# A change to a kernel

A Trainium2 kernel in Tile for eight cores. Each change is traced through the code before it is run; then its result is given, and at the end why.

## The inputs

From the reference program:

~~~python
D_MODEL = 1024
BATCH = 1
SEQ = 256
DEPTH = 2
CHUNK = 64
Q_BLOCK = 128
D_FF = 2816
NORM_EPS = 1e-6
A_HEADS = 4
A_QK_DIM = 64
A_V_DIM = 2 * A_QK_DIM
A_WIDTH = A_HEADS * A_V_DIM
A_COLS = 3 * A_WIDTH
B_HEAD_DIM = 64
B_WIDTH = D_MODEL - A_WIDTH
B_HEADS = B_WIDTH // B_HEAD_DIM
B_DECAY_RANK = 64
B_A_RANK = 64
B_GATE_RANK = 128
B_VRES_RANK = 32
B_LN_EPS = 64e-5
B_COLS = 3 * B_WIDTH + B_DECAY_RANK + B_A_RANK + B_GATE_RANK
B_SPLITS = [B_WIDTH, 2 * B_WIDTH, 3 * B_WIDTH, 3 * B_WIDTH + B_DECAY_RANK,
            3 * B_WIDTH + B_DECAY_RANK + B_A_RANK]
EVEN_IN = A_COLS + B_COLS
C_HEADS = 4
C_QK_DIM = D_MODEL // C_HEADS
C_V_DIM = 2 * C_QK_DIM
C_QK_WIDTH = C_HEADS * C_QK_DIM
C_V_WIDTH = C_HEADS * C_V_DIM
ODD_IN = 2 * C_QK_WIDTH + 2 * C_V_WIDTH
N_EVEN = (DEPTH + 1) // 2
N_ODD = DEPTH // 2
kernel_name = 'hybrid_diffattn_rwkv7_retention_macaron'
~~~

The reference program's inputs, by name, type and shape, before any split over the cores:

~~~text
x: bfloat16 [1, 256, 1024]
norms: bfloat16 [2, 6, 1024]
ffn_wgu: bfloat16 [2, 2, 1024, 5632]
ffn_wd: bfloat16 [2, 2, 2816, 1024]
even_w_in: bfloat16 [1, 1024, 3328]
even_w_out: bfloat16 [1, 1024, 1024]
diff_lam: bfloat16 [1, 4, 64]
diff_subln: bfloat16 [1, 128]
rwkv_mu: bfloat16 [1, 1792]
rwkv_vec: bfloat16 [1, 7, 512]
rwkv_w_up: bfloat16 [1, 64, 512]
rwkv_a_up: bfloat16 [1, 64, 512]
rwkv_g_up: bfloat16 [1, 128, 512]
rwkv_v0: bfloat16 [0, 512]
rwkv_v_down: bfloat16 [0, 512, 32]
rwkv_v_up: bfloat16 [0, 32, 512]
odd_w_in: bfloat16 [1, 1024, 6144]
odd_w_out: bfloat16 [1, 2048, 1024]
~~~

## The kernel

This version passes the check below.

~~~python
import math
import numpy as np
import ml_dtypes
import concourse.bass as bass
import concourse.tile as tile
from concourse import mybir
BF = mybir.dt.bfloat16
F32 = mybir.dt.float32
I32 = mybir.dt.int32
A = mybir.AluOpType
AF = mybir.ActivationFunctionType
NR = 8
SEQ = 256
D = 1024
T = 128
KT = 8
FF = 352
FSZ = (128, 128, 96)
EXPH = math.exp(-0.5)
def input_shard_spec():
    ax = ("core_a", "core_b", "hbm")
    return {
        "ffn_wd": (None, None, ax, None),
        "odd_w_out": (None, ax, None),
        "rwkv_w_up": (None, None, ax),
        "rwkv_a_up": (None, None, ax),
        "rwkv_g_up": (None, None, ax),
        "rwkv_vec": (None, None, ax),
    }
def _shared_consts():
    p = np.arange(128)
    ident = np.eye(128, dtype=np.float32)
    ones = np.ones((128, 128), np.float32)
    cent = np.zeros((128, 64), np.float32)
    cent[:64] = np.eye(64) - 1.0 / 64
    strict_u = (p[:, None] < p[None, :]).astype(np.float32)
    incl_u = (p[:, None] <= p[None, :]).astype(np.float32)
    strict_l = strict_u.T
    blk16 = (p[:, None] // 16 == p[None, :] // 16).astype(np.float32)
    parts = [ident, ones, cent, strict_u, incl_u, strict_l, strict_u * blk16, strict_l * blk16]
    parts.append(strict_l * (1 - blk16))
    return np.concatenate(parts, axis=1).astype(ml_dtypes.bfloat16)
def _core_consts():
    out = np.zeros((NR, 128, 640), np.float32)
    i = np.arange(SEQ, dtype=np.float64)
    dist = np.abs(i[:, None] - i[None, :])
    allowed = (i[None, :] // 64) <= (i[:, None] // 64)
    for c in range(NR):
        h = c // 2
        slope = 2.0 ** (-8.0 / 4 * (h + 1))
        bias = np.where(allowed, -slope * dist, -1.0e30)
        out[c, :, 0:128] = bias[0:128, 0:128]
        out[c, :, 128:384] = bias[128:256, :]
        g = 1.0 - 2.0 ** (-5.0 - h)
        dm = np.where(allowed, np.exp(math.log(g) * dist), 0.0) / 16.0
        out[c, :, 384:512] = dm[0:128, 0:128].T
        out[c, :, 512:640] = dm[128:256, 0:128].T
    return out
MANUAL = {mybir.EngineType.PE, mybir.EngineType.Activation, mybir.EngineType.DVE}
class Conductor:
    def __init__(self):
        self.streams, self.events, self.pe = [], {}, 0.0
    def add(self, gen, ready):
        self.streams.append([gen, ready, None])
    def run(self):
        while self.streams:
            best = None
            for s in self.streams:
                if s[2] is not None:
                    if s[2] not in self.events:
                        continue
                    s[1] = max(s[1], self.events[s[2]])
                    s[2] = None
                key = (max(s[1], self.pe), s[1])
                if best is None or key < best[0]:
                    best = (key, s)
            s = best[1]
            try:
                r = next(s[0])
            except StopIteration:
                self.streams.remove(s)
                continue
            if r[0] == "wait":
                s[2] = r[1]
            elif r[0] == "set":
                self.events[r[1]] = s[1] + r[2]
            elif r[0] == "spawn":
                self.add(r[1], s[1])
            else:
                start = max(s[1], self.pe)
                self.pe = start + r[0]
                s[1] = self.pe + r[1]
class K:
    def __init__(self, tc, ins, outs):
        self.tc, self.nc, self.ins, self.outs = tc, tc.nc, ins, outs
    def wt(self, H, shape, dt, tag, bufs=1):
        return self.work.tile(shape, dt, tag=f"{tag}{H}", name=f"{tag}{H}", bufs=bufs)
    def pmm(self, H, dt=F32):
        return self.ps.tile([128, 512 if dt is F32 else 1024], dt, tag=f"mm{H}", name=f"mm{H}", bufs=2)
    def pst(self, H, dt=F32):
        return self.ps.tile([128, 512 if dt is F32 else 1024], dt, tag=f"st{H}", name=f"st{H}", bufs=1)
    def pat(self, H, dt=F32):
        return self.ps.tile([128, 512 if dt is F32 else 1024], dt, tag=f"at{H}", name=f"at{H}", bufs=1)
    def rsq(self, H, src, parts, n, scale, eps, tag):
        nc = self.nc
        ln = self.wt(H, [128, n], F32, tag + "l")[0:parts, :]
        out = self.wt(H, [128, n], F32, tag + "o")[0:parts, :]
        if eps is None:
            nc.scalar.activation(ln, src, AF.Ln, scale=scale)
        else:
            nc.scalar.activation(ln, src, AF.Ln, scale=scale, bias=eps[0:parts, :])
        nc.scalar.activation(out, ln, AF.Exp, scale=-0.5)
        return out
    def sigm(self, out, src, tmp, nbias=None, scale=-1.0):
        nc = self.nc
        if nbias is None:
            nc.scalar.activation(tmp, src, AF.Exp, scale=scale)
        else:
            nc.scalar.activation(tmp, src, AF.Exp, scale=scale, bias=nbias)
        n = tmp.shape[0]
        nc.scalar.activation(tmp, tmp, AF.Ln, bias=self.one1[0:n, :])
        nc.scalar.activation(out, tmp, AF.Exp, scale=-1.0)
    def wdma(self, out, in_):
        i = self.nc.sync.dma_start(out=out, in_=in_)
        if self.paced is not None:
            if len(self.paced) >= 3:
                self.tc.add_manual_dep(
                    i.ins, self.paced[-3].ins.name,
                    mybir.DependencyInfo(mybir.DependencyClass.Sync, mybir.DependencyReason.DATA),
                    reason="pace weight loads")
            self.paced.append(i)
    def load_all(self):
        nc, ins, W, C = self.nc, self.ins, self.wp, self.cp
        shared = nc.inline_tensor(_shared_consts(), name="shared_consts")
        percore = nc.inline_tensor(_core_consts(), name="core_consts")
        xa = [self.work.tile([128, D], BF, tag="big", name=f"xin{H}", bufs=4) for H in range(2)]
        sc = C.tile([128, 1088], BF, name="sc")
        nrow = C.tile([96, 128], BF, name="nrow")
        xo = C.tile([32, D], BF, name="xo")
        nc.sync.dma_start(out=xa[0][:], in_=ins["x"][0, 0:128, :])
        nc.scalar.dma_start(out=sc[:, 0:256], in_=shared[:, 0:256])
        nc.scalar.dma_start(out=nrow[:], in_=ins["norms"].rearrange("l i (k p) -> (l i k) p", p=128))
        nc.scalar.dma_start(out=xa[1][:], in_=ins["x"][0, 128:256, :])
        pid = nc.sync.partition_id()
        h = pid // 2
        m = pid % 2
        self.wgu, self.wd = {}, {}
        self.paced = None
        def ffn_gu(l, i, split):
            wg = W.tile([128, KT, 2 * FF], BF, tag="wgu", name=f"wgu{l}{i}", bufs=2)
            src = ins["ffn_wgu"]
            for k0 in range(0, KT, split):
                s = src[l, i, k0 * 128:(k0 + split) * 128, :].rearrange("(k p) (g c) -> p k g c", p=128, g=2)
                for g in range(2):
                    self.wdma(out=wg[:, k0:k0 + split, g * FF:(g + 1) * FF],
                                      in_=s[:, :, g, bass.ds(pid * FF, FF)])
            self.wgu[l, i] = wg
        def ffn_d(l, i):
            wd = W.tile([128, 3, D], BF, tag="wd", name=f"wd{l}{i}", bufs=2)
            s = ins["ffn_wd"]
            for j in range(2):
                self.wdma(out=wd[:, j, :], in_=s[l, i, j * 128:(j + 1) * 128, :])
            self.wdma(out=wd[0:96, 2, :], in_=s[l, i, 256:352, :])
            self.wd[l, i] = wd
        ffn_gu(0, 0, 2)
        for H in range(2):
            self.wdma(out=xo[16 * H:16 * H + 16, :], in_=ins["x"][0, bass.ds(pid * 16 + 128 * H, 16), :])
        ffn_d(0, 0)
        self.paced = []
        self.wdma(out=sc[:, 256:1088], in_=shared[:, 256:1088])
        self.xin, self.xo = xa, xo
        self.ident = sc[:, 0:128]
        self.ones = sc[:, 128:256]
        self.cent = sc[0:64, 256:320]
        self.su_iu = sc[:, 320:576]
        self.sl = sc[:, 576:704]
        self.su_sl16 = sc[:, 704:960]
        self.sl16 = sc[:, 832:960]
        self.off16 = sc[:, 960:1088]
        we = W.tile([128, KT, 1024], BF, tag="win", name="we")
        src = ins["even_w_in"]
        cols = [(384, 1536 + pid * 64, 64), (448, 2048 + pid * 64, 64), (512, 2560 + pid * 64, 64), (576, None, 256),
                (0, h * 128, 128), (128, 512 + h * 128, 128), (256, 1024 + pid * 64, 64),
                (320, 1024 + h * 128 + (1 - m) * 64, 64)]
        for dst, off, n in cols:
            s = src[0, :, 3072:3328] if off is None else src[0, :, bass.ds(off, n)]
            self.wdma(out=we[:, :, dst:dst + n], in_=s.rearrange("(k p) c -> p k c", p=128))
        self.we = we
        prow = C.tile([32, 128], BF, name="prow")
        nc.gpsimd.memset(prow[:], 0.0)
        mu = ins["rwkv_mu"]
        q = nc.sync
        self.wdma(out=prow[0:1, 0:64], in_=mu[0:1, bass.ds(pid * 64, 64)])
        self.wdma(out=prow[0:1, 64:128], in_=mu[0:1, bass.ds(512 + pid * 64, 64)])
        self.wdma(out=prow[1:2, 0:64], in_=mu[0:1, bass.ds(1024 + pid * 64, 64)])
        self.wdma(out=prow[1:2, 64:128], in_=mu[0:1, 1536:1600])
        self.wdma(out=prow[2:3, 0:64], in_=mu[0:1, 1600:1664])
        self.wdma(out=prow[3:4, :], in_=mu[0:1, 1664:1792])
        self.wdma(out=prow[4:11, 0:64], in_=ins["rwkv_vec"][0, :, :])
        self.wdma(out=prow[11:12, 0:64], in_=ins["diff_subln"][0:1, bass.ds(m * 64, 64)])
        wup = C.tile([128, 64], BF, name="wup")
        aup = C.tile([64, 64], BF, name="aup")
        gup = C.tile([128, 64], BF, name="gup")
        self.wdma(out=wup[64:128, :], in_=ins["rwkv_w_up"][0])
        self.wdma(out=aup[:], in_=ins["rwkv_a_up"][0])
        self.wdma(out=gup[:], in_=ins["rwkv_g_up"][0])
        self.wup, self.aup, self.gup = wup, aup, gup
        pc = C.tile([128, 640], F32, name="pc")
        self.wdma(out=pc[:], in_=percore[bass.ds(pid, 1), :, :].rearrange("o p c -> p (o c)"))
        self.biasA, self.biasB = pc[:, 0:128], pc[:, 128:384]
        self.dmask = [pc[:, 384:512], pc[:, 512:640]]
        lamr = C.tile([1, 256], BF, name="lamr")
        self.wdma(out=lamr[:], in_=ins["diff_lam"][0].rearrange("(o a) b -> o (a b)", o=1))
        self.nrow, self.prow, self.lamr = nrow, prow, lamr
        woe = W.tile([128, D], BF, name="woe")
        self.wdma(out=woe[0:64, :], in_=ins["even_w_out"][0, bass.ds(pid * 64, 64), :])
        self.wdma(out=woe[64:128, :], in_=ins["even_w_out"][0, bass.ds(512 + pid * 64, 64), :])
        self.woe = woe
        ffn_gu(0, 1, 2)
        ffn_d(0, 1)
        ffn_gu(1, 0, 2)
        ffn_d(1, 0)
        woo = W.tile([128, 2, D], BF, name="woo")
        self.wdma(out=woo[:], in_=ins["odd_w_out"][0].rearrange("(j p) c -> p j c", p=128))
        self.woo = woo
        wo = W.tile([128, KT, 1024], BF, tag="win", name="wo")
        src = ins["odd_w_in"]
        for dst, off in ((0, h * 256), (256, 1024 + h * 256), (512, 2048 + pid * 256), (768, 4096 + pid * 256)):
            self.wdma(out=wo[:, :, dst:dst + 256],
                              in_=src[0, :, bass.ds(off, 256)].rearrange("(k p) c -> p k c", p=128))
        self.wo = wo
        ffn_gu(1, 1, 2)
        ffn_d(1, 1)
    def prep_small(self):
        nc, C, W = self.nc, self.cp, self.work
        pt = self.pst(0, BF)
        nc.tensor.transpose(pt[:, 0:96], self.nrow[:], self.ident[0:96, 0:96])
        g = C.tile([128, 2, 6, KT], F32, name="g")
        nc.vector.tensor_copy(g[:].rearrange("p l i k -> p (l i k)"), pt[:, 0:96])
        for i in (1, 5):
            nc.vector.tensor_scalar(g[:, :, i, :], g[:, :, i, :], 0.5, None, A.mult)
        self.g = g
    def prep_x(self):
        nc, C = self.nc, self.cp
        ptx = self.pst(1, BF)
        for k in range(KT):
            nc.tensor.transpose(ptx[:, k * 32:(k + 1) * 32], self.xo[:, k * 128:(k + 1) * 128], self.ident[0:32, 0:32])
        self.x = []
        for H in range(2):
            x = C.tile([128, KT, 16], F32, name=f"x{H}")
            nc.vector.tensor_copy(x[:], ptx[:, 0:256].rearrange("p (k t) -> p k t", k=KT)[:, :, H * 16:H * 16 + 16])
            self.x.append(x)
    def prep_even(self):
        nc, C, W = self.nc, self.cp, self.work
        pt = self.pat(1, BF)
        nc.tensor.transpose(pt[:, 0:32], self.prow[:], self.ident[0:32, 0:32])
        pv = C.tile([128, 32], F32, name="pv")
        nc.vector.tensor_copy(pv[:], pt[:, 0:32])
        one_m = C.tile([128, 4], F32, name="one_m")
        nc.vector.tensor_scalar(one_m[:], pv[:, 0:4], -1.0, 1.0, A.mult, A.add)
        self.mu, self.one_m = pv, one_m
        v = lambda i: pv[0:64, 4 + i:5 + i]
        hw = C.tile([64, 4], F32, name="hw")
        nc.vector.tensor_scalar(hw[:, 0:1], v(0), -1.0, None, A.mult)
        nc.vector.tensor_scalar(hw[:, 1:2], v(1), -1.0, None, A.mult)
        nc.vector.tensor_scalar(hw[:, 2:3], v(3), -1.0, 1.0, A.mult, A.add)
        self.w0n, self.a0n, self.kaq = (hw[:, i:i + 1] for i in range(3))
        self.kk_g, self.ka, self.rk_g, self.lnw, self.lnb = v(2), v(3), v(4), v(5), v(6)
        sl = C.tile([64, 1], F32, name="sl")
        nc.vector.tensor_scalar(sl[:], pv[0:64, 11:12], 0.8, None, A.mult)
        self.subln = sl[:]
        lp = C.tile([1, 2, 64], F32, name="lp")
        lr = self.lamr[:].rearrange("o (a b) -> o a b", a=4)
        nc.vector.tensor_mul(lp[:, 0, :], lr[:, 0, :], lr[:, 1, :])
        nc.vector.tensor_mul(lp[:, 1, :], lr[:, 2, :], lr[:, 3, :])
        ls = C.tile([1, 2], F32, name="ls")
        nc.vector.reduce_sum(ls[:], lp[:], axis=mybir.AxisListType.X)
        nc.scalar.activation(ls[:], ls[:], AF.Exp)
        lam = C.tile([1, 1], F32, name="lam")
        nc.vector.scalar_tensor_tensor(lam[:], ls[:, 1:2], -1.0, ls[:, 0:1], A.mult, A.add)
        nc.vector.tensor_scalar(lam[:], lam[:], -1.0, -0.2, A.mult, A.add)
        onef = C.tile([1, 128], F32, name="onef")
        nc.vector.memset(onef[:], 1.0)
        pl = self.pat(1)
        nc.tensor.matmul(pl[:, 0:1], lhsT=onef[:], rhs=lam[:], start=True, stop=True)
        nlam = C.tile([128, 1], F32, name="nlam")
        nc.vector.tensor_copy(nlam[:], pl[:, 0:1])
        self.nlam = nlam[:]
        self.zerof = C.tile([64, 128], F32, name="zerof")
        nc.vector.memset(self.zerof[:], 0.0)
    def first_h(self, H):
        nc = self.nc
        x = self.xin[H]
        sq = self.work.tile([128, D], BF, tag="junk", name="fsq")
        ss = self.wt(H, [128, 1], F32, "fss")
        nc.scalar.activation(sq[:], x[:], AF.Square, accum_out=ss[:])
        rs = self.rsq(H, ss[:], 128, 1, 1.0 / D, self.eps6, "fr")
        dg = self.wt(H, [128, 128], BF, "fdg")
        nc.vector.tensor_scalar(dg[:], self.ident[:], rs, None, A.mult)
        hT = self.work.tile([128, KT, T], BF, tag="big", name="fh", bufs=4)
        for hb in range(2):
            pt = self.pmm(H)
            for k in range(4):
                nc.tensor.matmul(pt[:, k * 128:(k + 1) * 128], lhsT=x[:, (4 * hb + k) * 128:(4 * hb + k + 1) * 128],
                                 rhs=dg[:], start=True, stop=True)
            if hb == 0:
                g0 = self.g[:, 0, 0, 0:4].unsqueeze(2).to_broadcast([128, 4, T])
                nc.vector.tensor_tensor(hT[:, 0:4, :], pt[:].rearrange("p (k t) -> p k t", k=4), g0, A.mult)
            else:
                for k in range(4, 8):
                    nc.scalar.mul(hT[:, k, :], pt[:, (k - 4) * 128:(k - 3) * 128], self.g[:, 0, 0, k:k + 1])
        yield (600, 1200)
        return lambda k: hT[:, k, :]
    def mmk(self, out, w, c0, n, h):
        for k in range(KT):
            self.nc.tensor.matmul(out, lhsT=w[:, k, c0:c0 + n], rhs=h(k), start=(k == 0), stop=(k == KT - 1))
    def out_proj(self, H, lhs_list, rhs_list, extra=None):
        nc = self.nc
        n = 128 + (16 if extra is not None else 0)
        part = self.part.tile([128, NR, n], BF, tag=f"part{n}", name="part", bufs=2 if n == 128 else 1)
        for hb in range(2):
            ps = self.pmm(H)
            for mi in range(4):
                mt = hb * 4 + mi
                for j, (wt, rt) in enumerate(zip(lhs_list, rhs_list)):
                    nc.tensor.matmul(ps[:, mi * 128:(mi + 1) * 128], lhsT=wt[:, mt * 128:(mt + 1) * 128], rhs=rt,
                                     start=(j == 0), stop=(j == len(lhs_list) - 1))
            o = part[:, :, hb * 64:(hb + 1) * 64].rearrange("p s (m t) -> p m s t", m=4)
            i = ps[:].rearrange("p (m s t) -> p m s t", m=4, s=NR)
            if hb == 0:
                nc.scalar.copy(o, i)
            else:
                nc.vector.tensor_copy(o, i)
            if hb == 0:
                yield (256 * len(lhs_list), 0)
        if extra is not None:
            nc.vector.tensor_copy(part[:, :, 128:144], extra)
        return part
    def exchange_rs(self, key, part, n=128):
        cc = self.cc
        land = self.lands[key]
        lv = land[:].rearrange("p (r f) -> p r f", r=NR)
        sem = self.sems.pop(0)
        inc = cc.remote_dma_broadcast_einops(lv, part[:], remote_sem=sem, rearrange="R p S f -> S p R f")
        cc.wait_inc(sem, inc, acquire=[land[:]])
        return lv
    def exchange_ag(self, key, src, n):
        cc = self.cc
        land = self.lands[key]
        lv = land[:].rearrange("p (r f) -> p r f", r=NR)
        sem = self.sems.pop(0)
        inc = cc.remote_dma_broadcast_einops(lv, src, remote_sem=sem, repeat="R p f -> S p R f")
        cc.wait_inc(sem, inc, acquire=[land[:]])
        return lv
    def colsum(self, H, sq):
        nc = self.nc
        ps = self.pat(H)
        for k in range(KT):
            nc.tensor.matmul(ps[:, 0:16], lhsT=self.ones[:], rhs=sq[:, k, :], start=(k == 0), stop=(k == KT - 1))
        return ps[:, 0:16]
    def reduce_norm(self, H, lv, gi, gnext, key):
        nc = self.nc
        f = self.pst(H)
        for r in range(NR):
            nc.tensor.matmul(f[:, 0:128], lhsT=self.ident[:], rhs=lv[:, r, 0:128], start=(r == 0), stop=(r == NR - 1))
        fv = f[:, 0:128].rearrange("p (k t) -> p k t", k=KT)
        sq = self.wt(H, [128, KT, 16], BF, "sq")
        nc.scalar.activation(sq[:], fv, AF.Square)
        yield (540, 550)
        ss = self.colsum(H, sq)
        fg = self.wt(H, [128, KT, 16], F32, "fg")
        gb = self.g[:, gi[0], gi[1], :].unsqueeze(2).to_broadcast([128, KT, 16])
        nc.vector.tensor_tensor(fg[:], fv, gb, A.mult)
        rs = self.rsq(H, ss, 128, 16, 1.0 / D, self.eps6, "r1")
        rb = rs.unsqueeze(1).to_broadcast([128, KT, 16])
        nc.vector.tensor_tensor(fg[:], fg[:], rb, A.mult)
        x = self.x[H]
        nc.vector.tensor_tensor(x[:], x[:], fg[:], A.add)
        if gnext is None:
            yield (200, 1300)
            return None
        sq2 = self.wt(H, [128, KT, 16], BF, "sq2")
        nc.scalar.activation(sq2[:], x[:], AF.Square)
        yield (200, 1700)
        ss2 = self.colsum(H, sq2)
        xg = self.wt(H, [128, KT, 16], F32, "xg")
        gb2 = self.g[:, gnext[0], gnext[1], :].unsqueeze(2).to_broadcast([128, KT, 16])
        nc.vector.tensor_tensor(xg[:], x[:], gb2, A.mult)
        rs2 = self.rsq(H, ss2, 128, 16, 1.0 / D, self.eps6, "r2")
        hs = self.wt(H, [128, KT, 16], BF, "hs")
        nc.vector.tensor_tensor(hs[:], xg[:], rs2.unsqueeze(1).to_broadcast([128, KT, 16]), A.mult)
        lv = self.exchange_ag(("a",) + key + (H,), hs[:].rearrange("p k t -> p (k t)"), 128)
        hv = lv.rearrange("p r (k t) -> p r k t", k=KT)
        if gnext[1] == 2:
            hc = self.work.tile([128, KT, NR, 16], BF, tag="big", name="hc", bufs=4)
            nc.vector.tensor_copy(hc[:], lv.rearrange("p r (k t) -> p k r t", k=KT))
            self.hc[H] = lambda k: hc[:, k, :, :].rearrange("p r t -> p (r t)")
        yield (200, 900 + 1700)
        return lambda k: hv[:, :, k, :]
    def ffn(self, l, i, h, H):
        nc = self.nc
        wg, wd = self.wgu[l, i], self.wd[l, i]
        act = self.wt(H, [128, 3, T], BF, "act")
        s = self.wt(H, [128, 3, T], F32, "fs")
        pg = self.pmm(H)
        pu = self.pmm(H)
        G = pg[:, 0:384].rearrange("p (j t) -> p j t", j=3)
        U = pu[:, 0:384].rearrange("p (j t) -> p j t", j=3)
        for j, sz in enumerate(FSZ):
            self.mmk(G[0:sz, j, :], wg, j * 128, sz, h)
            self.sigm(s[0:sz, j, :], G[0:sz, j, :], s[0:sz, j, :])
            nc.vector.tensor_tensor(s[0:sz, j, :], s[0:sz, j, :], G[0:sz, j, :], A.mult)
            yield (520, 0)
        for j, sz in enumerate(FSZ):
            self.mmk(U[0:sz, j, :], wg, FF + j * 128, sz, h)
            nc.vector.tensor_tensor(act[0:sz, j, :], s[0:sz, j, :], U[0:sz, j, :], A.mult)
            yield (520, 0 if j < 2 else 500)
        part = yield from self.out_proj(H, [wd[0:sz, j, :] for j, sz in enumerate(FSZ)],
                                        [act[0:sz, j, :] for j, sz in enumerate(FSZ)])
        lv = self.exchange_rs(("r", l, 2 * i, H), part)
        yield (770, 2300)
        return lv
    def even_a(self, H, h):
        nc, W, E = self.nc, self.work, self.ep
        we = self.we
        qk = E.tile([128, 2, T], BF, name=f"qk{H}")
        ps = self.pat(H)
        self.mmk(ps[:, 0:128], we, 0, 128, h)
        self.mmk(ps[:, 128:256], we, 128, 128, h)
        for k in range(KT):
            nc.tensor.matmul(ps[:, 256:384], lhsT=self.hc[H](k), rhs=we[:, k, 256:384], start=(k == 0), stop=(k == KT - 1))
        nc.scalar.copy(qk[:].rearrange("p a t -> p (a t)"), ps[:, 0:256])
        v = E.tile([128, 128], BF, name=f"va{H}")
        nc.scalar.copy(v[:], ps[:, 256:384])
        self.kT[H], self.vA[H] = qk[:, 1, :], v
        yield (1600, 500)
        if H == 0:
            yield ("set", "qk0", 0)
        else:
            yield ("wait", "qk0")
        nk = H + 1
        bias = self.biasA if H == 0 else self.biasB
        es, cs = [], []
        pscs = self.pat(H)
        for mp in range(2):
            psc = pscs[:, mp * 256:mp * 256 + 256]
            for kb in range(nk):
                nc.tensor.matmul(psc[:, kb * 128:(kb + 1) * 128], lhsT=qk[64 * mp:64 * mp + 64, 0, :],
                                 rhs=self.kT[kb][64 * mp:64 * mp + 64, :], start=True, stop=True)
            s = self.wt(H, [128, 256], F32, "s")[:, 0:nk * 128]
            nc.vector.scalar_tensor_tensor(s, psc[:, 0:nk * 128], 0.125, bias, A.mult, A.add)
            mx = self.wt(H, [128, 1], F32, "mx")
            nc.vector.reduce_max(mx[:], s, axis=mybir.AxisListType.X)
            nmx = self.wt(H, [128, 1], F32, "nmx")
            nc.vector.tensor_scalar(nmx[:], mx[:], -1.0, None, A.mult)
            e = self.wt(H, [128, 256], F32, f"e{mp}")[:, 0:nk * 128]
            sm = self.wt(H, [128, 1], F32, f"sm{mp}")
            nc.scalar.activation(e, s, AF.Exp, bias=nmx[:], accum_out=sm[:])
            rc = self.wt(H, [128, 1], F32, f"rc{mp}")
            nc.vector.reciprocal(rc[:], sm[:])
            es.append(e)
            cs.append(rc)
        yield (64 * 2 * nk, 4000)
        nc.vector.tensor_scalar(cs[1][:], cs[1][:], self.nlam, None, A.mult)
        t = self.wt(H, [128, 256], F32, "s")[:, 0:nk * 128]
        nc.vector.tensor_scalar(t, es[1], cs[1][:], None, A.mult)
        p = self.wt(H, [128, 256], BF, "pp")[:, 0:nk * 128]
        nc.vector.scalar_tensor_tensor(p, es[0], cs[0][:], t, A.mult, A.add)
        ptp = self.pat(H, BF)
        for kb in range(nk):
            nc.tensor.transpose(ptp[:, kb * 128:(kb + 1) * 128], p[:, kb * 128:(kb + 1) * 128], self.ident[:])
        pT = self.wt(H, [128, 256], BF, "pT")[:, 0:nk * 128]
        nc.scalar.copy(pT, ptp[:, 0:nk * 128])
        yield (64 * nk, 600)
        po = self.pat(H)
        for kb in range(nk):
            nc.tensor.matmul(po[:, 0:128], lhsT=pT[:, kb * 128:(kb + 1) * 128], rhs=self.vA[kb][:],
                             start=(kb == 0), stop=(kb == nk - 1))
        sq = self.wt(H, [128, 128], BF, "asq")
        ss = self.wt(H, [128, 1], F32, "ass")
        nc.scalar.activation(sq[:], po[:, 0:128], AF.Square, accum_out=ss[:])
        oa = self.wt(H, [128, 64], BF, "oa")
        nc.scalar.copy(oa[:], po[:, 0:64])
        rs = self.rsq(H, ss[:], 128, 1, 1.0 / 128, self.eps6, "ar")
        dg = self.wt(H, [128, 128], BF, "dg")
        nc.vector.tensor_scalar(dg[:], self.ident[:], rs, None, A.mult)
        yield (64 * nk, 2000)
        pr = self.pat(H)
        nc.tensor.matmul(pr[0:64, 0:128], lhsT=oa[:], rhs=dg[:], start=True, stop=True)
        nc.vector.tensor_scalar(self.mixT[H][0:64, :], pr[0:64, 0:128], self.subln, None, A.mult)
        yield (64, 300)
        yield ("set", ("A", H), 0)
    def even_b(self, H, h):
        nc, E = self.nc, self.ep
        we = self.we
        ct = EXPH
        zt = {}
        if H == 0:
            self.zprev = {}
        else:
            yield ("wait", "z0")
        tiles = ((384, 128), (512, 128), (640, 64), (704, 128))
        f32 = lambda tag: self.wt(H, [64, T], F32, tag)
        def zproj(t):
            c0, n = tiles[t]
            ps = self.pmm(H)
            self.mmk(ps[0:n, 0:128], we, c0, n, h)
            zb = E.tile([128, 1 + T], F32, name=f"zb{H}{t}")
            if H == 0:
                nc.vector.memset(zb[:, 0:1], 0.0)
                self.zprev[t] = zb
            else:
                nc.vector.tensor_copy(zb[0:n, 0:1], self.zprev[t][0:n, T:T + 1])
            nc.scalar.copy(zb[0:n, 1:T + 1], ps[0:n, 0:128])
            za = self.wt(H, [128, T], F32, "za", 4)
            nc.vector.tensor_scalar(za[0:n, :], ps[0:n, 0:128], self.one_m[0:n, t:t + 1], None, A.mult)
            zt[t] = (zb, za)
        def shift(t, p0, p1, out):
            zb, za = zt[t]
            nc.vector.scalar_tensor_tensor(out, zb[p0:p1, 0:T], self.mu[p0:p1, t:t + 1], za[p0:p1, :], A.mult, A.add)
            return out
        zproj(1)
        xw = self.wt(H, [128, T], F32, "xw")
        shift(1, 64, 128, xw[64:128, :])
        tw = self.wt(H, [128, T], BF, "tw")
        self.sigm(xw[64:128, :], xw[64:128, :], xw[64:128, :], scale=-2.0)
        nc.vector.tensor_scalar(tw[64:128, :], xw[64:128, :], 2.0, -1.0, A.mult, A.add)
        yield (520, 0)
        zproj(2)
        xa = self.wt(H, [64, T], BF, "xa")
        shift(2, 0, 64, xa[:])
        yield (520, 0)
        zproj(0)
        k = shift(0, 64, 128, E.tile([64, T], F32, name=f"k{H}")[:])
        kkr = f32("kkr")
        nc.vector.tensor_scalar(kkr[:], k, self.kk_g, None, A.mult)
        sq = self.wt(H, [64, T], BF, "ksq")
        nc.scalar.activation(sq[:], kkr[:], AF.Square)
        r = shift(0, 0, 64, E.tile([64, T], F32, name=f"r{H}")[:])
        yield (520, 300)
        pu = self.pst(H)
        nc.tensor.matmul(pu[0:64, 0:128], lhsT=self.wup[64:128, :], rhs=tw[64:128, :], start=True, stop=True)
        th = f32("wth")
        self.sigm(th[:], pu[0:64, 0:128], th[:], nbias=self.w0n)
        nc.tensor.matmul(pu[0:64, 128:256], lhsT=self.aup[:], rhs=xa[:], start=True, stop=True)
        S = E.tile([64, 1 + T], F32, name=f"S{H}")
        nc.vector.memset(S[:, 0:1], 0.0)
        nc.vector.tensor_tensor_scan(S[:, 1:T + 1], th[:], self.zerof[:], 0.0, A.add, A.add)
        bm = E.tile([64, 2], F32, name=f"bm{H}")
        nc.vector.tensor_scalar(bm[:, 0:1], S[:, 64:65], ct, None, A.mult)
        nc.vector.tensor_scalar(bm[:, 1:2], S[:, 64:65], -ct, None, A.mult)
        av = f32("av")
        self.sigm(av[:], pu[0:64, 128:256], av[:], nbias=self.a0n)
        ep = E.tile([64, 1 + T], F32, name=f"ep{H}")
        nc.scalar.activation(ep[:], S[:], AF.Exp, bias=bm[:, 0:1], scale=-ct)
        en = f32("en")
        nc.scalar.activation(en[:], S[:, 1:T + 1], AF.Exp, bias=bm[:, 1:2], scale=ct)
        kf = f32("kf")
        nc.vector.tensor_scalar(kf[:], av[:], self.ka, self.kaq, A.mult, A.add)
        nc.tensor.matmul(pu[0:64, 256:384], lhsT=self.ones[0:64, 0:64], rhs=sq[:], start=True, stop=True)
        rm = f32("rm")
        nc.vector.tensor_scalar(rm[:], pu[0:64, 256:384], 1e-24, None, A.max)
        rn = self.rsq(H, rm[:], 64, T, 1.0, None, "rn")
        yield (200, 0)
        zproj(3)
        yield (520, 0)
        if H == 0:
            yield ("set", "z0", 0)
        v = shift(1, 0, 64, E.tile([64, T], F32, name=f"v{H}")[:])
        vb = self.wt(H, [64, T], BF, "vb")
        nc.vector.tensor_copy(vb[:], v)
        kk = f32("kk")
        nc.vector.tensor_mul(kk[:], kkr[:], rn)
        ar = E.tile([64, 2, T], BF, name=f"ar{H}")
        bk = E.tile([64, 2, T], BF, name=f"bk{H}")
        b = f32("b")
        nc.vector.tensor_mul(b[:], kk[:], av[:])
        nc.vector.tensor_mul(ar[:, 0, :], kk[:], ep[:, 0:T])
        nc.vector.tensor_mul(bk[:, 0, :], b[:], en[:])
        nc.vector.tensor_mul(ar[:, 1, :], r, ep[:, 1:T + 1])
        kp = f32("kp")
        nc.vector.tensor_mul(kp[:], k, kf[:])
        nc.vector.tensor_mul(bk[:, 1, :], kp[:], en[:])
        yield (1, 3200)
        arf = ar[:].rearrange("p a t -> p (a t)")
        ps1 = self.pmm(H)
        nc.tensor.matmul(ps1[:, 0:256], lhsT=bk[:, 0, :], rhs=arf, start=True, stop=True)
        nc.tensor.matmul(ps1[:, 256:384], lhsT=ar[:, 0, :], rhs=bk[:, 0, :], start=True, stop=True)
        UT = self.wt(H, [128, 2, 128], BF, "UT", 2)
        nc.vector.tensor_mul(UT[:, 0, :], ps1[:, 0:128], self.su_sl16[:, 0:128])
        nc.vector.tensor_mul(UT[:, 1, :], ps1[:, 256:384], self.sl16[:])
        ps2 = self.pmm(H)
        nc.tensor.matmul(ps2[:, 0:256], lhsT=bk[:, 1, :], rhs=arf, start=True, stop=True)
        NM = self.wt(H, [128, 128], BF, "NM", 2)
        UR = E.tile([128, 128], BF, name=f"UR{H}")
        To = self.wt(H, [128, 128], BF, "To")
        AR = E.tile([128, 256], BF, name=f"AR{H}")
        vc = E.tile([128, 64], BF, name=f"vc{H}")
        nw = 64 * (H + 1)
        yield (330, 600)
        for step in range(3):
            U, Tt = UT[:, 0, :], UT[:, 1, :]
            pq = self.pmm(H)
            nc.tensor.matmul(pq[:, 0:128], lhsT=Tt, rhs=U, start=True, stop=True)
            nc.tensor.matmul(pq[:, 128:256], lhsT=U, rhs=Tt, start=True, stop=True)
            if step == 0:
                nc.vector.tensor_tensor(NM[:], self.ident, U, A.subtract)
                nc.vector.tensor_mul(To[:], ps1[:, 256:384], self.off16)
                nc.vector.tensor_mul(UR[:], ps1[:, 128:256], self.su_iu[:, 128:256])
                nc.vector.tensor_mul(AR[:], ps2[:, 0:256], self.su_iu[:])
            UT = self.wt(H, [128, 2, 128], BF, "UT", 2)
            nc.scalar.copy(UT[:].rearrange("p a t -> p (a t)"), pq[:, 0:256])
            yield (128, 500)
            pn = self.pst(H)
            nc.tensor.matmul(pn[:, 0:128], lhsT=UT[:, 1, :], rhs=NM[:], start=True, stop=True)
            NM2 = self.wt(H, [128, 128], BF, "NM", 2)
            nc.vector.tensor_tensor(NM2[:], pn[:, 0:128], NM[:], A.add)
            NM = NM2
            if step == 0:
                nc.tensor.matmul(pn[:, 128:192], lhsT=vb[:], rhs=self.cent, start=True, stop=True)
                nc.scalar.copy(vc[:], pn[:, 128:192])
                rk = self.wt(H, [64, T], BF, "rk")
                nc.vector.scalar_tensor_tensor(rk[:], r, self.rk_g, kp[:], A.mult, A.mult)
            elif step == 1:
                px = self.pmm(H)
                nc.tensor.matmul(px[:, 0:64], lhsT=AR[:, 0:128], rhs=vc[:], start=True, stop=True)
                if H == 1:
                    nc.tensor.matmul(px[:, 64:128], lhsT=ar[:, 0, :], rhs=self.ident[0:64, 0:64], start=True, stop=True)
                X = self.wt(H, [128, nw], BF, "X")
                nc.vector.tensor_copy(X[:], px[:, 0:nw])
        yield (64, 350)
        pp = self.pmm(H)
        nc.tensor.matmul(pp[:, 0:128], lhsT=To[:], rhs=NM[:], start=True, stop=True)
        nc.tensor.matmul(pp[:, 128:256], lhsT=NM[:], rhs=To[:], start=True, stop=True)
        P = self.wt(H, [128, 2, 128], BF, "UT", 2)
        nc.scalar.copy(P[:].rearrange("p a t -> p (a t)"), pp[:, 0:256])
        py1 = self.pst(H)
        nc.tensor.matmul(py1[:, 0:nw], lhsT=NM[:], rhs=X[:], start=True, stop=True)
        y = self.wt(H, [128, nw], BF, "ys", 2)
        nc.vector.tensor_copy(y[:], py1[:, 0:nw])
        yield (190, 450)
        for lev in range(3):
            p2 = None
            if lev < 2:
                p2 = self.pmm(H)
                nc.tensor.matmul(p2[:, 0:128], lhsT=P[:, 1, :], rhs=P[:, 0, :], start=True, stop=True)
                if lev == 0:
                    nc.tensor.matmul(p2[:, 128:256], lhsT=P[:, 0, :], rhs=P[:, 1, :], start=True, stop=True)
            pyl = self.pst(H)
            nc.tensor.matmul(pyl[:, 0:nw], lhsT=P[:, 0, :], rhs=y[:], start=True, stop=True)
            if lev < 2:
                P = self.wt(H, [128, 2, 128], BF, "UT", 2)
                n = 256 if lev == 0 else 128
                nc.scalar.copy(P[:].rearrange("p a t -> p (a t)")[:, 0:n], p2[:, 0:n])
            y2 = self.wt(H, [128, nw], BF, "ys", 2)
            if lev == 0:
                nc.vector.tensor_tensor(y2[:], y[:], pyl[:, 0:nw], A.subtract)
            elif lev == 1:
                nc.vector.tensor_tensor(y2[:], y[:], pyl[:, 0:nw], A.add)
            else:
                nc.vector.scalar_tensor_tensor(y2[:], pyl[:, 0:nw], -1.0, y[:], A.mult, A.subtract)
            y = y2
            yield (190 if lev < 2 else 64, 400)
            if lev == 0:
                pb = self.pst(H)
                nc.tensor.matmul(pb[0:64, 0:128], lhsT=self.ones[0:64, 0:64], rhs=rk[:], start=True, stop=True)
                bonus = E.tile([64, T], F32, name=f"bonus{H}")
                nc.vector.tensor_mul(bonus[:], pb[0:64, 0:128], v)
                xg = self.wt(H, [128, T], F32, "xgg")
                zb, za = zt[3]
                nc.vector.scalar_tensor_tensor(xg[:], zb[:, 0:T], self.mu[:, 3:4], za[:], A.mult, A.add)
                sg = self.wt(H, [128, T], BF, "sg")
                self.sigm(sg[:], xg[:], xg[:])
        SA = y[:, 0:64]
        if H == 1:
            pq = self.pmm(H)
            nc.tensor.matmul(pq[0:64, 0:128], lhsT=y[:, 64:128], rhs=UR[:], start=True, stop=True)
            Q = self.wt(H, [64, 128], BF, "Q")
            nc.vector.tensor_tensor(Q[:], pq[0:64, 0:128], ar[:, 1, :], A.add)
            yield (64, 350)
            yield ("wait", "Sf")
            el = self.wt(H, [64, 1], F32, "el")
            nc.scalar.activation(el[:], bm[:, 1:2], AF.Exp)
            S0 = E.tile([64, 64], BF, name="S0")
            nc.vector.tensor_scalar(S0[:], self.Sf[:], el[:], None, A.mult)
        py = self.pmm(H)
        nc.tensor.matmul(py[0:64, 0:128], lhsT=vc[:], rhs=AR[:, 128:256], start=True, stop=False)
        nc.tensor.matmul(py[0:64, 0:128], lhsT=SA, rhs=UR[:], start=False, stop=(H == 0))
        if H == 1:
            nc.tensor.matmul(py[0:64, 0:128], lhsT=S0[:], rhs=Q[:], start=False, stop=True)
        sqy = self.wt(H, [64, T], BF, "sqy")
        nc.scalar.activation(sqy[:], py[0:64, 0:128], AF.Square)
        yield (128, 450)
        pv = self.pst(H)
        nc.tensor.matmul(pv[0:64, 0:128], lhsT=self.ones[0:64, 0:64], rhs=sqy[:], start=True, stop=True)
        nc.tensor.matmul(pv[0:64, 128:256], lhsT=self.gup[:], rhs=sg[:], start=True, stop=True)
        rs = self.rsq(H, pv[0:64, 0:128], 64, T, 1.0 / 64, self.eps5, "rv")
        yn = f32("yn")
        nc.vector.tensor_tensor(yn[:], py[0:64, 0:128], rs, A.mult)
        nc.vector.tensor_scalar(yn[:], yn[:], self.lnw, self.lnb, A.mult, A.add)
        nc.vector.tensor_add(yn[:], yn[:], bonus[:])
        nc.vector.tensor_tensor(self.mixT[H][64:128, :], yn[:], pv[0:64, 128:256], A.mult)
        yield (128, 1700)
        yield ("set", ("B", H), 0)
        if H == 0:
            ptb = self.pmm(H, BF)
            nc.tensor.transpose(ptb[:, 0:64], bk[:, 0, :], self.ident[0:64, 0:64])
            nc.tensor.transpose(ptb[:, 64:128], bk[:, 1, :], self.ident[0:64, 0:64])
            bkt = self.wt(H, [128, 128], BF, "bkt")
            nc.vector.tensor_copy(bkt[:], ptb[:, 0:128])
            yield (64, 400)
            pst = self.pmm(H)
            nc.tensor.matmul(pst[0:64, 0:64], lhsT=bkt[:, 64:128], rhs=vc[:], start=True, stop=False)
            nc.tensor.matmul(pst[0:64, 0:64], lhsT=bkt[:, 0:64], rhs=SA, start=False, stop=True)
            Sf = E.tile([64, 64], F32, name="Sf")
            nc.vector.tensor_scalar(Sf[:], pst[0:64, 0:64], ep[:, T:T + 1], None, A.mult)
            self.Sf = Sf
            yield (64, 300)
            yield ("set", "Sf", 0)
    def odd(self, H, h):
        nc, W, E = self.nc, self.work, self.ep
        wo = self.wo
        qk = E.tile([128, 4, T], BF, name=f"oqk{H}")
        ps = self.pmm(H)
        for c in range(4):
            self.mmk(ps[:, c * 128:(c + 1) * 128], wo, c * 128, 128, h)
            yield (520, 0)
        nc.scalar.copy(qk[:].rearrange("p c t -> p (c t)"), ps[:])
        psv = self.pmm(H)
        for k in range(KT):
            nc.tensor.matmul(psv[:, 0:256], lhsT=self.hc[H](k), rhs=wo[:, k, 512:768], start=(k == 0), stop=(k == KT - 1))
        v = E.tile([128, 256], BF, name=f"ov{H}")
        nc.vector.tensor_copy(v[:], psv[:, 0:256])
        self.okT[H], self.ov[H] = qk, v
        yield (1030, 0)
        if H == 0:
            yield ("set", "oqk0", 500)
        psg = self.pmm(H)
        for c in range(2):
            self.mmk(psg[:, c * 128:(c + 1) * 128], wo, 768 + c * 128, 128, h)
            yield (520, 0)
        sg = self.wt(H, [128, 256], F32, "e0")
        self.sigm(sg[:], psg[:, 0:256], sg[:])
        nc.vector.tensor_tensor(sg[:], sg[:], psg[:, 0:256], A.mult)
        nk = H + 1
        if H == 1:
            yield ("wait", "oqk0")
        pss = self.pmm(H)
        sd = self.wt(H, [128, 2, T], BF, "sd")
        for kb in range(nk):
            for d in range(2):
                nc.tensor.matmul(pss[:, kb * 128:(kb + 1) * 128], lhsT=self.okT[kb][:, 2 + d, :], rhs=qk[:, d, :],
                                 start=(d == 0), stop=(d == 1))
        for kb in range(nk):
            msk = self.dmask[0] if kb == H else self.dmask[1]
            nc.vector.tensor_tensor(sd[:, kb, :], pss[:, kb * 128:(kb + 1) * 128], msk, A.mult)
        yield (128 * nk, 500)
        py = self.pmm(H)
        for vt in range(2):
            for kb in range(nk):
                nc.tensor.matmul(py[:, vt * 128:(vt + 1) * 128], lhsT=self.ov[kb][:, vt * 128:(vt + 1) * 128],
                                 rhs=sd[:, kb, :], start=(kb == 0), stop=(kb == nk - 1))
        sq = self.wt(H, [128, 2, T], BF, "pT")
        nc.scalar.activation(sq[:].rearrange("p a t -> p (a t)"), py[:, 0:256], AF.Square)
        yield (128 * nk, 500)
        pq = self.pst(H)
        for vt in range(2):
            nc.tensor.matmul(pq[:, 0:128], lhsT=self.ones[:], rhs=sq[:, vt, :], start=(vt == 0), stop=(vt == 1))
        z = self.wt(H, [128, 2, T], BF, "pp")
        nc.vector.tensor_tensor(z[:].rearrange("p a t -> p (a t)"), py[:, 0:256], sg[:], A.mult)
        yield (128, 0)
        part = yield from self.out_proj(H, [self.woo[:, 0, :], self.woo[:, 1, :]], [z[:, 0, :], z[:, 1, :]],
                             extra=pq[:, 0:128].rearrange("p (s t) -> p s t", s=NR))
        lv = self.exchange_rs(("r", 1, 1, H), part, 144)
        yield (512, 2500 + 1600)
        sv = lv[:, :, 128:144].rearrange("p (h m) t -> p h m t", m=2)
        sp = self.wt(H, [128, 4, 16], F32, "osp")
        nc.vector.tensor_tensor(sp[:], sv[:, :, 0, :], sv[:, :, 1, :], A.add)
        rs = self.rsq(H, sp[:].rearrange("p h t -> p (h t)"), 128, 64, 1.0 / 512, self.eps6, "or")
        rsv = rs.rearrange("p (h t) -> p h t", h=4)
        o = W.tile([128, NR, 128], BF, tag="big", bufs=4, name="oscl")
        for hh in range(4):
            rb = rsv[:, hh, :].unsqueeze(1).unsqueeze(1).to_broadcast([128, 2, KT, 16])
            eng = nc.vector if hh % 2 == 0 else nc.gpsimd
            eng.tensor_tensor(o[:, 2 * hh:2 * hh + 2, :].rearrange("p r (k t) -> p r k t", k=KT),
                              lv[:, 2 * hh:2 * hh + 2, 0:128].rearrange("p r (k t) -> p r k t", k=KT), rb, A.mult)
        return o
    def finish(self, H):
        nc, W = self.nc, self.work
        x = self.x[H]
        xb = self.wt(H, [128, 16, KT], BF, "xb")
        nc.vector.tensor_copy(xb[:].rearrange("p t k -> p k t"), x[:])
        yield (1, 300)
        pt = self.pst(H, BF)
        nc.tensor.transpose(pt[:, 0:128], xb[:].rearrange("p t k -> p (t k)"), self.ident[:])
        o = self.wt(H, [128, 128], BF, "ho")
        nc.vector.tensor_copy(o[:], pt[:, 0:128])
        lv = self.exchange_ag(("a", 1, 2, H), o[:], 128)
        dst = self.outs[0][0, H * 128:(H + 1) * 128, :].rearrange("(r t) (k d) -> (t k) r d", t=16, k=KT)
        (nc.sync if H == 0 else nc.scalar).dma_start(out=dst, in_=lv)
    def run(self):
        from contextlib import ExitStack
        tc, nc = self.tc, self.nc
        with ExitStack() as st:
            pool = lambda name, bufs: st.enter_context(tc.sbuf_pool(name=name, bufs=bufs))
            self.wp = pool("w", 1)
            self.cp = pool("c", 1)
            self.ep = pool("e", 1)
            self.lp = pool("l", 1)
            self.work = pool("work", 1)
            self.part = pool("part", 2)
            self.ps = st.enter_context(tc.psum_pool(name="ps", bufs=1))
            self.lands = {}
            for l in range(2):
                for s in range(3):
                    for H in range(2):
                        n = NR * (144 if (l == 1 and s == 1) else 128)
                        self.lands["r", l, s, H] = self.lp.tile([128, n], BF, name=f"lr{l}{s}{H}")
                    for H in range(2):
                        self.lands["a", l, s, H] = self.lp.tile([128, NR * 128], BF, name=f"la{l}{s}{H}")
            outs = [t[:] for t in self.lands.values()]
            self.hc = {}
            self.kT, self.vA, self.okT, self.ov = {}, {}, {}, {}
            with tc.collective(replica_groups=[list(range(8))], shared_outs=outs, sems=24) as cc:
                self.cc = cc
                self.sems = list(cc.sems)
                cst = self.cp.tile([128, 3], F32, name="cst")
                for i, val in enumerate((1.0, 1e-6, 64e-5)):
                    nc.vector.memset(cst[:, i:i + 1], val)
                self.one1, self.eps6, self.eps5 = (cst[:, i:i + 1] for i in range(3))
                nc.scalar.preload_act_table_set("natural_log_exp_and_others")
                self.load_all()
                self.prep_small()
                self.mixT = [self.ep.tile([128, T], BF, name=f"mix{H}") for H in range(2)]
                cond = Conductor()
                cond.add(self.main(0), 4500)
                cond.add(self.main(1), 7000)
                with tc.manual_schedule(engines=MANUAL):
                    cond.run()
    def mixer_even(self, H, h):
        yield ("spawn", self.even_b(H, h))
        yield ("spawn", self.even_a(H, h))
        yield ("wait", ("A", H))
        yield ("wait", ("B", H))
        part = yield from self.out_proj(H, [self.woe], [self.mixT[H][:]])
        lv = self.exchange_rs(("r", 0, 1, H), part)
        yield (256, 2300)
        return lv
    def main(self, H):
        h = yield from self.first_h(H)
        for l in range(2):
            lv = yield from self.ffn(l, 0, h, H)
            if l == 0 and H == 0:
                self.prep_x()
            h = yield from self.reduce_norm(H, lv, (l, 1), (l, 2), (l, 0))
            if l == 0:
                if H == 0:
                    self.prep_even()
                lv = yield from self.mixer_even(H, h)
            else:
                lv = yield from self.odd(H, h)
            h = yield from self.reduce_norm(H, lv, (l, 3), (l, 4), (l, 1))
            lv = yield from self.ffn(l, 1, h, H)
            h = yield from self.reduce_norm(H, lv, (l, 5), (1, 0) if l == 0 else None, (l, 2))
        yield from self.finish(H)
def kernel(tc, ins, outs):
    K(tc, ins, outs).run()
~~~

## The check

Each version is built for the chip and then run in the instruction-level simulator with its race detector on. The run must end, and the outputs must be finite and agree with the reference within bounds. A version can fail by a data race, a semaphore race, a deadlock, NaN or inf, wrong values, a read of memory that it has not written, or a refusal by the build. The simulator fills memory that was never written with NaN and refuses most reads of bytes that still belong to an earlier tile. Tile gives a tile its slot at its first write; tiles of one tag take their slots in the order in which the code first writes them, while other ready work may be reordered; a deadlock over slots is found when the kernel is built.

## Change 1, to the kernel above

~~~diff
--- before.py
+++ after.py
@@ -402,19 +402,25 @@
         wg, wd = self.wgu[l, i], self.wd[l, i]
         act = self.wt(H, [128, 3, T], BF, "act")
         s = self.wt(H, [128, 3, T], F32, "fs")
-        pg = self.pmm(H)
-        pu = self.pmm(H)
-        G = pg[:, 0:384].rearrange("p (j t) -> p j t", j=3)
-        U = pu[:, 0:384].rearrange("p (j t) -> p j t", j=3)
-        for j, sz in enumerate(FSZ):
-            self.mmk(G[0:sz, j, :], wg, j * 128, sz, h)
-            self.sigm(s[0:sz, j, :], G[0:sz, j, :], s[0:sz, j, :])
-            nc.vector.tensor_tensor(s[0:sz, j, :], s[0:sz, j, :], G[0:sz, j, :], A.mult)
-            yield (520, 0)
-        for j, sz in enumerate(FSZ):
-            self.mmk(U[0:sz, j, :], wg, FF + j * 128, sz, h)
-            nc.vector.tensor_tensor(act[0:sz, j, :], s[0:sz, j, :], U[0:sz, j, :], A.mult)
-            yield (520, 0 if j < 2 else 500)
+        bank = [self.pmm(H), self.pmm(H), self.pst(H)]
+        reg = lambda n: bank[n // 2][:, (n % 2) * 128:(n % 2) * 128 + 128]
+        def silu(js):
+            for j in js:
+                sz = FSZ[j]
+                self.sigm(s[0:sz, j, :], reg(j)[0:sz, :], s[0:sz, j, :])
+                nc.vector.tensor_tensor(s[0:sz, j, :], s[0:sz, j, :], reg(j)[0:sz, :], A.mult)
+        for n in range(6):
+            j, sz = n % 3, FSZ[n % 3]
+            self.mmk(reg(n)[0:sz, :], wg, (n // 3) * FF + j * 128, sz, h)
+            yield (520, 0 if n < 5 else 500)
+            if n == 1:
+                silu((0, 1))
+            elif n == 3:
+                silu((2,))
+                nc.vector.tensor_tensor(act[:, 0, :], s[:, 0, :], reg(3), A.mult)
+        for j in (1, 2):
+            sz = FSZ[j]
+            nc.vector.tensor_tensor(act[0:sz, j, :], s[0:sz, j, :], reg(3 + j)[0:sz, :], A.mult)
         part = yield from self.out_proj(H, [wd[0:sz, j, :] for j, sz in enumerate(FSZ)],
                                         [act[0:sz, j, :] for j, sz in enumerate(FSZ)])
         lv = self.exchange_rs(("r", l, 2 * i, H), part)
@@ -541,8 +547,10 @@
         pu = self.pst(H)
         nc.tensor.matmul(pu[0:64, 0:128], lhsT=self.wup[64:128, :], rhs=tw[64:128, :], start=True, stop=True)
         th = f32("wth")
+        nc.tensor.matmul(pu[0:64, 128:256], lhsT=self.aup[:], rhs=xa[:], start=True, stop=True)
+        pkk = self.pmm(H)
+        nc.tensor.matmul(pkk[0:64, 0:128], lhsT=self.ones[0:64, 0:64], rhs=sq[:], start=True, stop=True)
         self.sigm(th[:], pu[0:64, 0:128], th[:], nbias=self.w0n)
-        nc.tensor.matmul(pu[0:64, 128:256], lhsT=self.aup[:], rhs=xa[:], start=True, stop=True)
         S = E.tile([64, 1 + T], F32, name=f"S{H}")
         nc.vector.memset(S[:, 0:1], 0.0)
         nc.vector.tensor_tensor_scan(S[:, 1:T + 1], th[:], self.zerof[:], 0.0, A.add, A.add)
@@ -557,9 +565,8 @@
         nc.scalar.activation(en[:], S[:, 1:T + 1], AF.Exp, bias=bm[:, 1:2], scale=ct)
         kf = f32("kf")
         nc.vector.tensor_scalar(kf[:], av[:], self.ka, self.kaq, A.mult, A.add)
-        nc.tensor.matmul(pu[0:64, 256:384], lhsT=self.ones[0:64, 0:64], rhs=sq[:], start=True, stop=True)
         rm = f32("rm")
-        nc.vector.tensor_scalar(rm[:], pu[0:64, 256:384], 1e-24, None, A.max)
+        nc.vector.tensor_scalar(rm[:], pkk[0:64, 0:128], 1e-24, None, A.max)
         rn = self.rsq(H, rm[:], 64, T, 1.0, None, "rn")
         yield (200, 0)
         zproj(3)
@@ -613,11 +620,12 @@
             yield (128, 500)
             pn = self.pst(H)
             nc.tensor.matmul(pn[:, 0:128], lhsT=UT[:, 1, :], rhs=NM[:], start=True, stop=True)
+            if step == 0:
+                nc.tensor.matmul(pn[:, 128:192], lhsT=vb[:], rhs=self.cent, start=True, stop=True)
             NM2 = self.wt(H, [128, 128], BF, "NM", 2)
             nc.vector.tensor_tensor(NM2[:], pn[:, 0:128], NM[:], A.add)
             NM = NM2
             if step == 0:
-                nc.tensor.matmul(pn[:, 128:192], lhsT=vb[:], rhs=self.cent, start=True, stop=True)
                 nc.scalar.copy(vc[:], pn[:, 128:192])
                 rk = self.wt(H, [64, T], BF, "rk")
                 nc.vector.scalar_tensor_tensor(rk[:], r, self.rk_g, kp[:], A.mult, A.mult)
~~~

### Trace

1. The hunks in order.
 - `ffn`: the two `pmm` tiles holding G and U become `bank = [self.pmm(H), self.pmm(H), self.pst(H)]`, with six 128-column regions, two per bank. The silu and the multiply move behind later yields.
 - `even_b`, gates: the `aup` matmul moves in front of `self.sigm(th[:], ...)`. A new tile `pkk = self.pmm(H)` takes the `sq` sum, also in front of that `sigm`.
 - `even_b`, `rm`: it reads `pkk[0:64, 0:128]` in place of `pu[0:64, 256:384]`.
 - `even_b`, step 0: the `vb`/`cent` matmul moves in front of the `NM2` add.
 - No semaphore, landing buffer or SBUF shape changes.

2. `ffn` indices. `j, sz = n % 3, FSZ[n % 3]`, with weight column `(n // 3) * FF + j * 128`.
 - n=0: G0, bank 0, columns 0:128. n=1: G1, bank 0, columns 128:256.
 - n=2: G2, 96 rows, bank 1, columns 0:128. n=3: U0, weight column 352, bank 1, columns 128:256.
 - n=4: U1, column 480, bank 2. n=5: U2, column 608, 96 rows, bank 2.
 - `silu((0, 1))` reads reg 0 and 1 after n=1. `silu((2,))` reads reg 2 after n=3. `act[:, 0, :]` takes reg(3), and the final loop takes reg(4) with sz 128 and reg(5) with sz 96.
 
 Every region is written before it is read, over the same rows. Each DVE multiply has one PSUM and one SBUF input.

3. Accumulation bits in `ffn`. Does the `start=True` of reg(1) spoil reg(0)? The Trainium skill's PSUM page says that such a matmul clears bits over the bank, not data. Group 0 has run all eight k before group 1 starts, so nothing accumulates onto reg(0) afterwards. The same holds for banks 1 and 2.

4. Slots in `ffn`. `mm{H}` has two, and `st{H}` and `at{H}` have one each, so both halves fill the 8 banks. `out_proj` takes `pmm` twice. The first reuse needs bank 0, whose readers are in `silu((0, 1))`, and the second needs bank 1, whose last reader is `act[:, 0, :]`. Both are written in the code earlier. `pst` is first written at n=4, and the earlier `f` of `reduce_norm` had its last read before that.

5. Can another stream ask for `st1` while `ffn` of H=1 holds it? `prep_x`, called by `main(0)`, does `ptx = self.pst(1, BF)`. If it were emitted between n=4 of H=1 and the last act multiply, PE would wait for a DVE instruction placed behind the `ptx` copies on DVE, which is a cycle. The conductor decides:
 - s0: first_h at 4500, pe 5100, ready 6300. n=0 ends 6820, n=1 ends 7340.
 - s1 (7000): first_h runs 7340 to 7940, ready 9140.
 - s0: n=2 to 8460, n=3 to 8980, n=4 to 9500. s1: n=0 to 10020. s0: n=5 to 10540, ready 11040.
 - s1: n=1 to 11060. s0: first half of out_proj to 11828. s1: n=2 to 12348. s0: second half to 13118, ready 13118+2300=15418.
 - s1: n=3 to 13638, n=4 to 14158, n=5 to 14678, ready 15178.
 - 15178 is below 15418, so s1 resumes first: it emits the act multiplies for j=1 and 2, then half of out_proj, with pe 15946. Only then does s0 emit `prep_x`.
 
 The `st1` readers precede `ptx` by 240 units of conductor time. The order is computed at build time, so this margin is fixed. No deadlock.

6. Other borrowings: `prep_even` uses `pat(1)`, which `ffn` does not touch. The tail of `even_b` for H=0 uses `pmm(0)` and reads each tile in its own segment. The yield costs of `ffn` are unchanged (five of (520, 0), one of (520, 500)), so the order of streams and of `self.sems.pop(0)` is as before.

7. `pkk`. Its write needs the `mm` slot of the second-last `pmm` tile, `zproj(2)`, whose readers, the scalar copy and the `za` op, are earlier. Its operand `sq` (64 rows) is written by `nc.scalar.activation(sq[:], kkr[:], AF.Square)`. Its reader `rm` is emitted in the same segment, and `zproj(3)` then takes the other slot. `ps1`, `ps2` and `pq` keep their order: `pq` waits for the `To` and `UR` multiplies, which do not need `pq`. Closed.

8. The moved `aup` matmul. Two consecutive PE matmuls now write the tile `pu`:
 - `lhsT=self.wup[64:128, :], rhs=tw[64:128, :]` into `pu[0:64, 0:128]`;
 - `lhsT=self.aup[:], rhs=xa[:]` into `pu[0:64, 128:256]`.
 
 The first contracts over SBUF partitions 64 to 127, hence rows 64 to 127 of the array. `aup` is a `[64, 64]` tile and `xa` `[64, T]`, so the second uses rows 0 to 63. These are disjoint row tiles of equal size, and both outputs lie in one bank, partitions 0 to 63, so in quadrants 0 and 1.

9. What orders them? The Trainium skill's page on TensorE says that tiles in distinct row groups run concurrently, starting about 4 ns apart, although they complete in program order. Its PSUM page says that two TensorE writes from different row tiles of one tiling mode into one bank × quadrant collide: error at 4 or more fp32 columns per matmul, and software must synchronise them. Here each writes 128 columns. Tile gives two TensorE instructions only queue order, which is stated to be insufficient across row tiles.

10. Was there an order before? The old text put `self.sigm(th[:], pu[0:64, 0:128], ...)` between them. Its first Exp is a ScalarE read of the bank; same-bank accesses of two engines are serialised within a tensor, so `aup` waited for that read, which waited for the `wup` matmul. Now the read comes after both. `pkk` also uses rows 0 to 63, but has its own bank. No instruction remains between the two writes into `pu`.

11. Do other unserialised pairs like this exist? In `even_a` the `mp` 0 and 1 scores use rows 0:64 and 64:128 in one bank, but the `scalar_tensor_tensor` read of `psc` lies between. `pv` in `even_b` has K=64 then K=128, whose rows overlap. So the `wup`/`aup` pair is the only one with disjoint rows and no read between.

12. Step 0 hunk. `pn[:, 0:128]` (K=128) is followed by `pn[:, 128:192]` with `vb` and `cent` (K=64, rows 0 to 63). The rows overlap, so these are not disjoint row tiles. `vb` was written by DVE before. `NM2` reads 0:128, which keep their data, and `vc` reads 128:192. Closed.

13. Weighing. Indices, slots, conductor order and accumulation all close. The open fault is the pair of row tiles writing `pu` with nothing but queue order between them, met in `even_b` for both halves on every core. It is a PSUM bank conflict between two accesses that nothing orders. The remaining doubt is whether the check's detector treats two matmuls of different row tiles as unordered. The forecast is a data race on `pu`.

Verdict before the run: it fails with a data race (chance of passing: 36 in 100).

### Result

The version failed with a data race.

~~~text
concourse.bass_interp.WorkerRaceCondition: Worker process crashed during simulation: 1 (exit code 1), 2 (exit code 1), 3 (exit code 1), 4 (exit code 1), 6 (exit code 1), 7 (exit code 1), 8 (exit code 1)
Worker 1 raised bass_rust.PsumBankConflict: PSUM bank conflict (core 0): PE WRITE(st0_767) and the earlier PE WRITE(st0_767) both use PSUM bank 0, partitions 0-31, and nothing orders them: the earlier instruction is PE instruction #539 and engine PE is only synchronized with PE instructions through #519. PSUM collision: two Tensor Engine matmuls from different row tiles (stationary operands at SBUF partitions 64 and 0, tiling mode 64x64) write the same PSUM bank quadrant (partitions 0-63 and 0-63) without ordering. The PE array runs different row tiles of one tiling mode concurrently; on trn2  [cut]
Prior Instruction I-768 :  PE Matmult out=[dt.float32@st0_767_set:[[512, 64], [1, 128]]] in=[dt.bfloat16@tw0_649_set+8192:[[128, 64], [1, 128]], dt.bfloat16@wup_193_set+4096:[[64, 64], [1, 64]]] start_tensor_calc=True stop_tensor_calc=True tile_size=(64, 64) tile_position=(64, 0) ldweights=False  layer=timed_kernel
Current Instruction I-770 :  PE Matmult out=[dt.float32@st0_767_set+128:[[512, 64], [1, 128]]] in=[dt.bfloat16@xa0_697_set:[[128, 64], [1, 128]], dt.bfloat16@aup_194_set:[[64, 64], [1, 64]]] start_tensor_calc=True stop_tensor_calc=True tile_size=(64, 64) tile_position=(0, 0) ldweights=False  update:S[PE_88]+=2 layer=timed_kernel
Prior Instruction Traceback:
File "kernel.py", line 875, in kernel
K(tc, ins, outs).run()
File "kernel.py", line 847, in run
cond.run()
File "kernel.py", line 79, in run
r = next(s[0])
File "kernel.py", line 548, in even_b
nc.tensor.matmul(pu[0:64, 0:128], lhsT=self.wup[
~~~

## Trying a fix

Steps 8 to 10 found this fault: the tail-cut message names `PE WRITE(st0_767)` twice, I-768 from `wup` at `tile_position=(64, 0)` and I-770 from `aup` at `(0, 0)`. A repair must separate their banks; `pkk` keeps the grouping, because its `sq` matmul already uses rows 0 to 63.

~~~diff
--- before.py
+++ after.py
@@ -548,6 +548,6 @@
         nc.tensor.matmul(pu[0:64, 0:128], lhsT=self.wup[64:128, :], rhs=tw[64:128, :], start=True, stop=True)
         th = f32("wth")
-        nc.tensor.matmul(pu[0:64, 128:256], lhsT=self.aup[:], rhs=xa[:], start=True, stop=True)
         pkk = self.pmm(H)
+        nc.tensor.matmul(pkk[0:64, 128:256], lhsT=self.aup[:], rhs=xa[:], start=True, stop=True)
         nc.tensor.matmul(pkk[0:64, 0:128], lhsT=self.ones[0:64, 0:64], rhs=sq[:], start=True, stop=True)
         self.sigm(th[:], pu[0:64, 0:128], th[:], nbias=self.w0n)
@@ -559,5 +559,5 @@
         nc.vector.tensor_scalar(bm[:, 1:2], S[:, 64:65], -ct, None, A.mult)
         av = f32("av")
-        self.sigm(av[:], pu[0:64, 128:256], av[:], nbias=self.a0n)
+        self.sigm(av[:], pkk[0:64, 128:256], av[:], nbias=self.a0n)
         ep = E.tile([64, 1 + T], F32, name=f"ep{H}")
         nc.scalar.activation(ep[:], S[:], AF.Exp, bias=bm[:, 0:1], scale=-ct)
~~~

`pu` then has one writer, and both writers of `pkk` use row tile (0, 0) with disjoint columns and complete single-matmul groups. No tile is added; both readers of `pkk` precede its reuse by `ps1`. The new risk is a wait between `av` on ScalarE and `rm` on DVE, which follows code order and closes no cycle. A fault hidden in the new `ffn` or in step 0 remains possible, though those traces close. Chance of passing: 88 in 100.

The patched version passed the check.

The run confirms that separate banks for `wup` and `aup` clear the conflict and that the forecast wait between `av` and `rm` closes no cycle; the patched version was not run on a chip. The patch cures the fault and keeps the matmul grouping. The order of the `av` read before the `rm` read is not new, though the try calls it a new risk: `rm` is written on DVE behind `kf`, which reads the finished `av`. Separating the banks is also not the only repair, as the try says it must be: putting the ScalarE read of `pu` back between the two matmuls would order them too. The `ffn` and step-0 hunks passed together with it; no run tested either alone.

## Why change 1 failed

The deciding rule is in the message and in the Trainium skill's PSUM page: different row tiles of one tiling mode may run concurrently, and software must order their writes to one bank quadrant. Queue order does not do so. Before the change, the first Exp of the `th` `sigm` read the bank between the two matmuls and so ordered them.

A chip would probably be harmed too: the same page reports a measured collision, error 1004 at 4 or more fp32 columns per matmul, and here each writes 128. This kernel on a chip: not run.

The trace in hindsight. Steps 8 to 10 decided it, and they hold.

Recounted, step 5's conductor times hold: 15178 against 15418, a margin of 240. The two exceptions in step 11 hold too.

The result settles step 13's doubt: the detector treats these two matmuls of different row tiles as unordered. The printed message names `st0` on core 0; that H=1 and the other cores meet the same pair is likely from the code. The patched version keeps the `ffn` and step-0 hunks and passes, which supports closing them.

To carry over. When a matmul is moved past an engine's read of the same PSUM bank, check whether that read was the only order between two matmuls whose stationary operands start at different row tiles (here partitions 64 and 0). If so, and they run in one tiling mode and their outputs share a bank and quadrant, give each row tile its own bank, or keep an order between them, such as that read.
